# A change to a kernel

A Trainium2 kernel in raw Bass for eight cores. Each change is traced through the code before it is run; then its result is given, and at the end why.

## The inputs

From the reference program:

~~~python
D_MODEL = 1024
BATCH = 1
SEQ = 2048
DEPTH = 1
CHUNK = 64
CONV_WIDTH = 3
D_CONV = D_MODEL
CONV_GROUPS = 16
HEAD_DIM = 64
N_Q_HEADS = 16
N_KV_HEADS = 2
GQA_GROUP = N_Q_HEADS // N_KV_HEADS
D_ATTN = N_Q_HEADS * HEAD_DIM
D_KV = N_KV_HEADS * HEAD_DIM
WINDOW = 128
WINDOW_CHUNKS = WINDOW // CHUNK
RMS_EPS = 1e-6
NEG_INF = -1e30
SPLIT_SIZES = (D_CONV, D_CONV, D_CONV, D_CONV,
               D_ATTN, D_KV, D_KV, D_ATTN,
               D_MODEL, D_MODEL)
SPLIT_POINTS = tuple(int(v) for v in np.cumsum(SPLIT_SIZES)[:-1])
D_IN_PROJ = int(sum(SPLIT_SIZES))
kernel_name = "hybrid_shortconv_swa_sink_gated_merge"
_drawn_inputs = setup_inputs
def setup_inputs(seed: int = 0) -> dict:
    key = jax.random.key(seed)
    ks = jax.random.split(key, 10)
    x = jax.random.normal(ks[0], (BATCH, SEQ, D_MODEL), jnp.float32)
    norm_pre = 1.0 + 0.05 * jax.random.normal(ks[1], (DEPTH, D_MODEL), jnp.float32)
    w_in = jax.random.normal(ks[2], (DEPTH, D_MODEL, D_IN_PROJ), jnp.float32) * D_MODEL ** -0.5
    conv_w = jax.random.normal(ks[3], (DEPTH, CONV_WIDTH, D_CONV), jnp.float32) * CONV_WIDTH ** -0.5
    sinks = 0.5 * jax.random.normal(ks[4], (DEPTH, N_Q_HEADS), jnp.float32)
    w_proj_a = jax.random.normal(ks[5], (DEPTH, D_CONV, D_MODEL), jnp.float32) * D_CONV ** -0.5
    w_proj_b = jax.random.normal(ks[6], (DEPTH, D_ATTN, D_MODEL), jnp.float32) * D_ATTN ** -0.5
    w_out = jax.random.normal(ks[7], (DEPTH, D_MODEL, D_MODEL), jnp.float32) * D_MODEL ** -0.5
    norm_post = 1.0 + 0.05 * jax.random.normal(ks[8], (DEPTH, D_MODEL), jnp.float32)
    return {"x": x, "norm_pre": norm_pre, "w_in": w_in, "conv_w": conv_w, "sinks": sinks,
            "w_proj_a": w_proj_a, "w_proj_b": w_proj_b, "w_out": w_out, "norm_post": norm_post}
def setup_inputs(seed=0):
    import zlib
    import numpy as np
    out = dict(_drawn_inputs(seed))
    spreads = {}
    factors = {'sinks': 8.0}
    for name, (base, spread) in spreads.items():
        noise = np.random.default_rng([zlib.crc32(name.encode()), seed]).standard_normal(out[name].shape)
        drawn = base * np.exp(spread * noise) if base else spread * noise
        out[name] = __import__('jax').numpy.asarray(drawn.astype(out[name].dtype))
    for name, factor in factors.items():
        out[name] = (out[name] * factor).astype(out[name].dtype)
    return out
~~~

## The kernel

This version passes the check below. Parts that the changes do not touch are left out, as marked.

~~~python
from contextlib import ExitStack
import numpy as np
import concourse.bass as bass
from concourse import mybir
CORES = 8
P = 128
D = 1024
KT = D // P
SEQ = 2048
T = SEQ // CORES
NT = T // P
CHUNK = 64
NC = T // CHUNK
HALO = CHUNK
TH = HALO + T
HD = 64
NH = 16
GROUPS = 2
PAIRS = NH // 2
CW = 3
TC = T + CW - 1
SCALE = HD ** -0.5
EPS = 1e-6
NEG = -1e30
WIDE = 512
NWIDE = D // WIDE
PIECE = 1024
RAW, RING = 5, 8
HEAD_JOBS = 6
HEAD_COLS = HEAD_JOBS * P
HEAD_PIECES = KT * HEAD_COLS // PIECE
HEAD_PARTS = [(0, 0, 2 * P), (None, 2 * P, HEAD_COLS)] + [(k, k * HEAD_COLS, (k + 1) * HEAD_COLS) for k in range(1, KT)]
HEAD_AT = [0]
for tile, begin, end in HEAD_PARTS:
    HEAD_AT.append(HEAD_AT[-1] + (tile is not None) * TH + end - begin + (tile == 0) * KT)
HEAD_SPLITS = []
for k in range(KT):
    for begin, end in ((0, 2 * P), (2 * P, HEAD_COLS)) if k < 2 else ((0, HEAD_COLS),):
        HEAD_SPLITS.append((k, begin, end))
SPLIT_PART = [max(n for n, (_, begin, _) in enumerate(HEAD_PARTS) if begin <= k * HEAD_COLS + at) for k, at, _ in HEAD_SPLITS]
SUMS_BESIDE = {HEAD_SPLITS[-4]: (0,), HEAD_SPLITS[-2]: (1,), HEAD_SPLITS[-1]: (2, 3)}
SPLITS_OF = [sum(part <= n for part in SPLIT_PART) for n in range(len(HEAD_PARTS))]
STAGE = 7 * PIECE // 2 + KT
RAW_AT = STAGE + D
GATE_PIECES = (HEAD_PIECES + 1, HEAD_PIECES + 2)
FIRST_RING = HEAD_PIECES + 3
RAW_FIRST = [sum(at < RAW_AT + (slot + 1) * PIECE for at in HEAD_AT[:-1]) * (RAW_AT + slot * PIECE < HEAD_AT[-1])
             for slot in range(RAW)]
WARM = 10
CHANNEL_MAJOR = ("q", "zb", "xa", "c", "za", "b")
CHUNKS = (
    [("kvq", 0)]
    + [(kind, 0) for kind in ("zb", "xa", "c", "za", "b")]
    + [(kind, 1) for kind in ("xa", "c", "za", "b", "q", "zb")]
    + [(kind, c) for c in range(NWIDE) for kind in ("ga", "pa")]
    + [(kind, c) for c in range(NWIDE) for kind in ("gb", "pb")]
)
TOKEN_MAJOR = ("ga", "pa", "gb", "pb")
JOBS, FIRST_JOB, PIECES = [], [], []
for chunk, (kind, at) in enumerate(CHUNKS):
    first = len(PIECES)
    FIRST_JOB.append(len(JOBS))
    if kind == "kvq":
        JOBS += [("v", 0, first, 0), ("k", 0, first, 1)] + [("q", n, first, n) for n in range(4)]
        PIECES += [chunk] * HEAD_PIECES
    elif kind in TOKEN_MAJOR:
        JOBS += [(kind, (at, t), first, t) for t in range(NT)]
        PIECES += [chunk] * 4
    else:
        JOBS += [(kind, at * 4 + n, first, n) for n in range(4)]
        PIECES += [chunk] * 4
FIRST_JOB.append(len(JOBS))
JOB = {(kind, tile): j for j, (kind, tile, _, _) in enumerate(JOBS)}
OUT_PIECE = len(PIECES)
PIECES += [len(CHUNKS)] * 4 + [len(CHUNKS) + 1] * 4
NPIECES = len(PIECES)
BLOCKS = [(HALO + t * P, HALO + (t + 1) * P) for t in range(NT)] + [(0, HALO)]
JOB_BANKS = 4
TURN_BANK, SCORE_BANK, VALUE_BANK = 4, 5, 6
EARLY_BANKS = (0, 1, 2, 3, VALUE_BANK, VALUE_BANK + 1, TURN_BANK, SCORE_BANK)
EARLY = HEAD_JOBS
JOB_BANK = [EARLY_BANKS[j] if j < len(EARLY_BANKS) else (j - EARLY) % JOB_BANKS for j in range(len(JOBS))]
DRAINED_WITH = [j + (kind in CHANNEL_MAJOR and n % 2 == 0) for j, (kind, _, _, n) in enumerate(JOBS)]
RELEASE = [(JOB_BANK[last], sum(DRAINED_WITH[i] == i and JOB_BANK[i] == JOB_BANK[last] for i in range(last + 1)))
           for last in DRAINED_WITH]
SIDE_BY_SIDE = {jobs[0]: jobs for jobs in (range(0, EARLY), range(EARLY, EARLY + 2))}
NORM_JOB, NORM_AFTER = EARLY, EARLY + 2
MEAN_JOB = 4
MEAN_AFTER = EARLY + 1
SQUARES = [(k, k + 1) for k in range(KT)]
ROWS_AT = {28: 0, 36: 1}
DRAINED_BESIDE = {j: [] for j in range(EARLY)}
DRAINED_BESIDE.update((j, [j]) for j in range(EARLY, len(JOBS)))
DRAINED_BESIDE[NORM_JOB] = [0, 1]
SPLIT_BESIDE = {**DRAINED_BESIDE, NORM_JOB: [], 1: [3], 3: [5], 8: [1]}
TURN_V_AFTER = 10
PAIR_STEPS = [tuple(j + n for n in (0, 1, 2, 3, 4, 6, 7)) for j in (13, 20, 28, 35)] + [
    tuple(JOB["q", 4] + n for n in steps) for steps in
    ((2, 3, 4, 5, 6, 8, 9), (5, 6, 7, 8, 8, 10, 11), (8, 9, 10, 11, 11, 12, 13), (10, 11, 12, 13, 13, 14, 15))]
VALUE_STEPS = [tuple(PAIR_STEPS[s][-1] + n for n in steps) for s, steps in ((1, (0, 1, 3)), (3, (0, 1, 3)))] + [
    (PAIR_STEPS[5][-1] + 1, PAIR_STEPS[5][-1] + 2, PAIR_STEPS[5][-1] + 3),
    (PAIR_STEPS[7][-1], PAIR_STEPS[7][-1] + 1, PAIR_STEPS[7][-1] + 2)]
VALUES_BEFORE_SCORES = [sum(values[0] < step[0] for values in VALUE_STEPS) for step in PAIR_STEPS]
SCORES_BEFORE_VALUES = [sum(step[0] <= values[0] for step in PAIR_STEPS) for values in VALUE_STEPS]
SCORES_AFTER, MAX_AT, EXP_AT, SUM_AT, PROBS_AT, TURN_AFTER, TURNED_AT = (
    {j: s for s, j in enumerate(step)} for step in zip(*PAIR_STEPS))
VALUES_AFTER, ATTENDED_AT, UB_AT = ({j: i for i, j in enumerate(step)} for step in zip(*VALUE_STEPS))
GATES = [(kind, tile) for kind, tile, _, n in JOBS if kind in ("za", "zb") and n % 2 == 1]
FIRST_COUNTS = {1: (4, 0, 0, 0, 0, 0), 2: (3, 1, 0, 0)}
HI_COUNTS = {4: (1, 2, 1, 0), 2: (2, 2)}
LO_COUNTS = {4: (0, 2, 1, 1), 2: (1, 3)}
def splits(counts):
    beside = {j: [] for j in range(len(JOBS))}
    for chunk in range(1, len(CHUNKS) + 1):
        pieces = [p for p in range(NPIECES) if PIECES[p] == chunk]
        jobs = range(FIRST_JOB[chunk - 1], FIRST_JOB[chunk])
        for j, n in zip(jobs, FIRST_COUNTS.get(chunk, counts[len(jobs)] if len(jobs) in counts else ())):
            beside[j] += pieces[:n]
            pieces = pieces[n:]
    return beside
HI_BESIDE = splits(HI_COUNTS)
LO_BESIDE = splits(LO_COUNTS)
def build_program():
    nc = bass.Bass("TRN2", target_bir_lowering=False)
    f32, f32r = mybir.dt.float32, mybir.dt.float32r
    ACT, ALU, AX = mybir.ActivationFunctionType, mybir.AluOpType, mybir.AxisListType
    def dram(name, shape, kind="ExternalInput"):
        return nc.dram_tensor(name, shape, f32, kind=kind).ap()
    head = [dram(f"head{n}", [P, HEAD_AT[n + 1] - HEAD_AT[n]]) for n in range(len(HEAD_PARTS))]
    x_own = dram("x_own", [NT, P, D])
    pieces = dram("pieces", [NPIECES - HEAD_PIECES, P, PIECE])
    small = dram("small", [P, CW * KT + PAIRS + 1])
    norm_post = dram("norm_post", [1, D])
    out = dram("out", [NT, P, D], kind="ExternalOutput")
    ctx = ExitStack()
    def sb(name, shape, dt=f32):
        return ctx.enter_context(nc.sbuf_tensor(name, shape, dt))
    def sem(name):
        return ctx.enter_context(nc.semaphore(name))
    early = sb("early", [P, RAW_AT + RAW * PIECE])
    w_raw = early[:, RAW_AT:].rearrange("p (r n) -> p r n", r=RAW)
    w_hi, w_lo = sb("w_hi", [P, RING, PIECE], f32r), sb("w_lo", [P, RING, PIECE], f32r)
    h_hi, h_lo = sb("h_hi", [P, KT, TH], f32r), sb("h_lo", [P, KT, TH], f32r)
    ua_hi, ua_lo = sb("ua_hi", [P, KT, T], f32r), sb("ua_lo", [P, KT, T], f32r)
    m_hi, m_lo = ua_hi, ua_lo
    ub_hi, ub_lo = sb("ub_hi", [P, KT, T], f32r), sb("ub_lo", [P, KT, T], f32r)
    queries = sb("queries", [P, 4, NC, P], f32r)
    keys = sb("keys", [P, GROUPS, 2, TH], f32r)
    v_hi, v_lo = sb("v_hi", [P, NC, P], f32r), sb("v_lo", [P, NC, P], f32r)
    probs = sb("probs", [P, 2, NC, P])
    pt_hi, pt_lo = sb("pt_hi", [P, GROUPS, NC, P], f32r), sb("pt_lo", [P, GROUPS, NC, P], f32r)
    gate_b = sb("gate_b", [P, KT, T])
    gate_raw = gate_b[:, :, :].rearrange("p k n -> p (k n)").rearrange("p (r n) -> p r n", n=PIECE)
    y = gate_b[:, :, :].rearrange("p k n -> p (k n)").rearrange("p (t d) -> p t d", t=NT)
    stage = early[:, 0:STAGE]
    gpre = early[:, 0:KT]
    def xt(k, n=1):
        at = HEAD_AT[[tile for tile, _, _ in HEAD_PARTS].index(k)] + (k == 0) * KT
        return early[:, at:at + n * TH]
    def head_raw(c):
        k, begin, end = HEAD_SPLITS[c]
        n = SPLIT_PART[c]
        at = HEAD_AT[n + 1] - HEAD_PARTS[n][2] + k * HEAD_COLS
        return early[:, at + begin:at + end]
    def head_split(ring, c):
        k, begin, end = HEAD_SPLITS[c]
        return ring[:, 0:HEAD_PIECES, :].rearrange("p r n -> p (r n)")[:, k * HEAD_COLS + begin:k * HEAD_COLS + end]
    v_turned, k_normed = stage[:, 0:TH], stage[:, TH:2 * TH]
    xa_s = stage[:, 0:4 * TC].rearrange("p (k n) -> p k n", k=4)
    cx = stage[:, 4 * TC:8 * TC].rearrange("p (k n) -> p k n", k=4)
    conv = stage[:, 8 * TC:8 * TC + 4 * T].rearrange("p (k n) -> p k n", k=4)
    merged = stage[:, 0:NT * D].rearrange("p (t d) -> p t d", t=NT)
    part_b = stage[:, NT * D:NT * (D + WIDE)].rearrange("p (t n) -> p t n", t=NT)
    gates = sb("gates", [P, 4, T])
    tanh_wide = gates[:, :, :].rearrange("p k n -> p (k n)").rearrange("p (t n) -> p t n", t=NT)
    x_rows = sb("x_rows", [P, NT, D])
    gpost = early[:, STAGE:RAW_AT]
    consts = sb("consts", [P, CW * KT + PAIRS + 1])
    taps = consts[:, 0:CW * KT].rearrange("p (w k) -> p w k", w=CW)
    sink = consts[:, CW * KT:CW * KT + PAIRS]
    halo_mask = consts[:, CW * KT + PAIRS:]
    nsink = sb("nsink", [P, PAIRS])
    mhalf = sb("mhalf", [P, len(BLOCKS)])
    x_ms, x_rstd, half_rstd = (sb(n, [P, len(BLOCKS)]) for n in ("x_ms", "x_rstd", "half_rstd"))
    row_squares = x_rows[:, :, :].rearrange("p t d -> p (t d)")
    last_squares = gates[:, :, :].rearrange("p k n -> p (k n)")
    row_sums = row_squares[:, 0:TH]
    def squares_of(k, n):
        at = row_squares[:, k * TH:(k + n) * TH] if k < KT - 2 else last_squares[:, (k - KT + 2) * TH:(k - KT + 2 + n) * TH]
        return at
    rstd, rstd2 = sb("rstd", [P, TH]), sb("rstd2", [P, TH])
    q_scale, q_nscale, top = (sb(n, [P, NC]) for n in ("q_scale", "q_nscale", "top"))
    ident = sb("ident", [P, P])
    twin = sb("twin", [P, 2, P])
    mx, negm, esum, esink, den, rden = (sb(n, [P, NC]) for n in ("mx", "negm", "esum", "esink", "den", "rden"))
    out_sq = sb("out_sq", [P, NT * NWIDE + 1])
    out_ms, out_rstd = sb("out_ms", [P, NT]), sb("out_rstd", [P, NT])
    bank = ctx.enter_context(nc.psum_tensor("bank", [P, 8, WIDE], f32))
    gate_raw_loaded = [sem(f"gate_raw_loaded{n}") for n in range(len(GATE_PIECES))]
    raw_loaded = [sem(f"raw_loaded{n}") for n in range(RAW)]
    head_hi_ready, head_lo_ready = sem("head_hi_ready"), sem("head_lo_ready")
    head_loaded = [sem(f"head_loaded{n}") for n in range(len(HEAD_PARTS))]
    rows_loaded = [sem(f"rows_loaded{n}") for n in range(NT)]
    consts_loaded, gpost_loaded = map(sem, ("consts_loaded", "gpost_loaded"))
    pool_set, ident_ready, twin_ready, nsink_ready = map(sem, ("pool_set", "ident_ready", "twin_ready", "nsink_ready"))
    xsq_done, sums_added, means_done, xms_ready, xrs_ready, rstd_spread, rstd_ready, rstd2_ready = map(
        sem, ("xsq_done", "sums_added", "means_done", "xms_ready", "xrs_ready", "rstd_spread", "rstd_ready", "rstd2_ready"))
    hhi_ready, hlo_ready = map(sem, ("hhi_ready", "hlo_ready"))
    whi_ready, wlo_ready = sem("whi_ready"), sem("wlo_ready")
    job_done = sem("job_done")
    bank_free = [sem(f"bank_free{n}") for n in range(8)]
    khi_ready, klo_ready, vT_done, vhi_ready, vlo_ready = map(
        sem, ("khi_ready", "klo_ready", "vT_done", "vhi_ready", "vlo_ready"))
    qhi_ready, tanh_ready, gate_ready = map(sem, ("qhi_ready", "tanh_ready", "gate_ready"))
    tap2_done, tap1_done, conv_done, gated_ready, tanh_normed = map(
        sem, ("tap2_done", "tap1_done", "conv_done", "gated_ready", "tanh_normed"))
    uahi_ready, ualo_ready = sem("uahi_ready"), sem("ualo_ready")
    scores_done, low_copied, scores_added, masked, max_ready, top_ready, negm_ready, exp_done = map(
        sem, ("scores_done", "low_copied", "scores_added", "masked", "max_ready", "top_ready", "negm_ready", "exp_done"))
    den_ready, rden_ready, probs_ready, pT_done, pthi_ready, ptlo_ready = map(
        sem, ("den_ready", "rden_ready", "probs_ready", "pT_done", "pthi_ready", "ptlo_ready"))
    values_done, attended, ubhi_ready, ublo_ready = map(sem, ("values_done", "attended", "ubhi_ready", "ublo_ready"))
    msum_ready, mT_done, mhi_ready, mlo_ready = map(sem, ("msum_ready", "mT_done", "mhi_ready", "mlo_ready"))
    rows_done, osq_done, oms_added, ors_ready, y_ready, res_added = map(
        sem, ("rows_done", "osq_done", "oms_added", "ors_ready", "y_ready", "res_added"))
    stored = sem("stored")
    def out_bank(t, begin, end):
        if (t, begin, end) == OUT_PARTS[-1]:
            return bank[:, TURN_BANK, 0:end - begin]
        c = begin // WIDE
        return bank[:, OUT_BANK[t][c], begin - c * WIDE:end - c * WIDE]
    def f(ap):
        return ap.bitcast(f32)
    def raw_slot(p):
        return RAW - 1 if p == HEAD_PIECES else (p - FIRST_RING) % RAW
    def raw_turn(p):
        return sum(raw_slot(o) == raw_slot(p) for o in (HEAD_PIECES, *range(FIRST_RING, p + 1)))
    def raw_of(p):
        return gate_raw[:, GATE_PIECES.index(p), :] if p in GATE_PIECES else w_raw[:, raw_slot(p), :]
    def raw_signal(p):
        if p in GATE_PIECES:
            return gate_raw_loaded[GATE_PIECES.index(p)], 16
        return raw_loaded[raw_slot(p)], 16 * raw_turn(p)
    def wlo_count(p):
        return p + 1 - HEAD_PIECES
    def job_bank(j):
        return bank[:, JOB_BANK[j], :]
    def pair_banks(j, n):
        return bank[:, JOB_BANK[j] - 1:JOB_BANK[j] + 1, TC - n:TC]
    def drained(j):
        return bank_free[RELEASE[j][0]], RELEASE[j][1]
    def frees(j):
        return bank_free[RELEASE[j][0]]
    def twice(ap):
        return ap.unsqueeze(1).to_broadcast([P, 2, ap.shape[1]])
    def piece_tile(ring, first, k, columns, wide=WIDE):
        per = PIECE // wide
        at = k % per * wide
        return ring[:, (first + k // per) % RING, at + columns.start:at + columns.stop]
    OUT_PARTS = [(0, 0, WIDE), (0, WIDE, D), (1, 0, WIDE), (1, WIDE, WIDE + WIDE // 2), (1, WIDE + WIDE // 2, D)]
    STORED_PARTS = [(t, begin, begin + WIDE) for t in range(NT) for begin in range(0, D, WIDE)]
    OUT_BANK = ((VALUE_BANK, VALUE_BANK + 1), (JOB_BANK[-4], JOB_BANK[-3]))
# ... lines 263 to 266 left out
    with ctx, nc.Block() as block:
        @block.sync
        def _(sp):
            def load(p):
                if p in GATE_PIECES:
                    pass
                elif raw_turn(p) == 1 and RAW_FIRST[raw_slot(p)]:
                    sp.wait_ge(head_lo_ready, SPLITS_OF[RAW_FIRST[raw_slot(p)] - 1])
                    sp.wait_ge(xsq_done, RAW_FIRST[raw_slot(p)] - 1)
                elif raw_turn(p) > 1:
                    sp.wait_ge(wlo_ready, wlo_count(p - RAW if p >= FIRST_RING + RAW else HEAD_PIECES))
                sp.dma_start(raw_of(p), pieces[p - HEAD_PIECES]).then_inc(raw_signal(p)[0], 16)
# ... lines 279 to 296 left out
        def _(pe):
            def three(dst, stationary, moving, first, last):
                (s_hi, s_lo), (v_hi_, v_lo_) = stationary, moving
                for n, (s, v) in enumerate(((s_hi, v_hi_), (s_hi, v_lo_), (s_lo, v_hi_))):
                    mm = nc.tensor.matmul(dst, s, v, start=first and n == 0, stop=last and n == 2)
                return mm
            def channel_tile(j, k, tokens):
                first, n = JOBS[j][2:]
                if n == 0 and k % 2 == 0:
                    pe.wait_ge(wlo_ready, wlo_count(first + k // 2))
                cols = slice(n * P, (n + 1) * P)
                return three(job_bank(j)[:, 0:tokens.stop - tokens.start], [piece_tile(w, first, k, cols) for w in (w_hi, w_lo)],
                             [h[:, k, tokens] for h in (h_hi, h_lo)], k == 0, k == KT - 1)
            def channel_job(j, tokens):
                for k in range(KT):
                    mm = channel_tile(j, k, tokens)
                mm.then_inc(job_done, 1)
            def channel_jobs(jobs, tokens):
                for k in range(KT):
                    for j in jobs:
                        mm = channel_tile(j, k, tokens)
                        if k == KT - 1:
                            mm.then_inc(job_done, 1)
            def head_tile(j, k):
                at = k * HEAD_COLS + j * P
                tokens = slice(0 if j < 2 else TH - TC, TH)
                return (job_bank(j)[:, 0:tokens.stop - tokens.start],
                        [w[:, 0:HEAD_PIECES, :].rearrange("p r n -> p (r n)")[:, at:at + P] for w in (w_hi, w_lo)],
                        [h[:, k, tokens] for h in (h_hi, h_lo)])
# ... lines 326 to 340 left out
            def token_job(j, first, t, halves, at):
                for k in range(KT):
                    if t == 0 and k % 2 == 0:
                        pe.wait_ge(wlo_ready, wlo_count(first + k // 2))
                    mm = three(job_bank(j), [u[:, k, at + t * P:at + (t + 1) * P] for u in halves],
                               [piece_tile(w, first, k, slice(0, WIDE)) for w in (w_hi, w_lo)], k == 0, k == KT - 1)
                mm.then_inc(job_done, 1)
            def values_turned():
                pe.wait_ge(*drained(JOB["v", 0]))
                pe.wait_ge(*drained(EARLY + 1))
                for c in range(NC):
                    mm = nc.tensor.transpose(bank[:, TURN_BANK, c * P:(c + 1) * P],
                                             v_turned[:, c * CHUNK:(c + 2) * CHUNK], ident[:, :])
                mm.then_inc(vT_done, 1)
            def scores(s):
                pe.wait_ge(*drained(JOB["q", s]))
                pe.wait_ge(klo_ready, 1)
                if s:
                    pe.wait_ge(scores_added, s)
# ... lines 360 to 368 left out
            def probs_turned(s):
                pe.wait_ge(probs_ready, s + 1)
                if s:
                    pe.wait_ge(ptlo_ready, s)
                else:
                    pe.wait_ge(vlo_ready, 1)
                for c in range(NC):
                    mm = nc.tensor.transpose(bank[:, TURN_BANK, c * P:(c + 1) * P], probs[:, s % 2, c, :], ident[:, :])
                mm.then_inc(pT_done, 1)
            def values(i):
                pe.wait_ge(ptlo_ready, 2 * i + 2)
                if i:
                    pe.wait_ge(attended, i)
                else:
                    for j in range(JOB_BANKS, EARLY):
                        pe.wait_ge(*drained(j))
                pe.wait_ge(scores_added, SCORES_BEFORE_VALUES[i])
                for c in range(NC):
                    mm = three(values_bank[:, c, :, :], [v[:, c, :] for v in (v_hi, v_lo)],
                               [pt[:, :, c, :] for pt in (pt_hi, pt_lo)], True, True)
                mm.then_inc(values_done, 1)
            def merged_turned(c, t):
                n = c * NT + t
                pe.wait_ge(msum_ready, n + 1)
                if n >= 2:
                    pe.wait_ge(mlo_ready, n - 1)
                for k in range(4):
                    at = c * WIDE + k * P
                    mm = nc.tensor.transpose(bank[:, TURN_BANK + n % 2, k * P:(k + 1) * P],
                                             merged[:, t, at:at + P], ident[:, :])
                mm.then_inc(mT_done, 1)
            def row_means():
                pe.wait_ge(sums_added, 4)
                for n, (begin, end) in enumerate(BLOCKS):
                    mm = nc.tensor.matmul(bank[0:end - begin, TURN_BANK, TH + 2 * n:TH + 2 * n + 2], row_sums[:, begin:end],
                                          mhalf[:, 0:2], start=True, stop=True)
                mm.then_inc(means_done, 1)
            def norm_spread():
                pe.wait_ge(xrs_ready, 1)
                pe.wait_ge(*drained(EARLY - 1))
                for n, (begin, end) in enumerate(BLOCKS):
                    mm = nc.tensor.matmul(bank[:, VALUE_BANK, begin:end], x_rstd[:, n:n + 1].to_broadcast([P, P]),
                                          ident[:, 0:end - begin], start=True, stop=True)
                pe.wait_ge(twin_ready, 1)
                for n in range(2):
                    mm = nc.tensor.matmul(bank[:, VALUE_BANK, TH + n:TH + NC:2], twin[:, n, :], x_rstd[:, 0:NT],
                                          start=True, stop=True)
                mm.then_inc(rstd_spread, 1)
# ... lines 417 to 419 left out
            for j, (kind, tile, first, n) in enumerate(JOBS):
# ... lines 421 to 442 left out
                if j == NORM_AFTER:
                    norm_spread()
                if j == TURN_V_AFTER:
                    values_turned()
                if j in TURN_AFTER:
# ... lines 448 to 456 left out
            def out_part(t, begin, end, half):
                c = begin // WIDE
                for k in range(half * 4, half * 4 + 4):
                    p = OUT_PIECE + half * 4 + c * 2 + k % 4 // 2
                    pe.wait_ge(wlo_ready, wlo_count(p))
                    pe.wait_ge(mlo_ready, half * NT + t + 1)
                    at = k % 2 * WIDE - c * WIDE
                    cols = slice(at + begin, at + end)
                    mm = three(out_bank(t, begin, end), [m[:, k, t * P:(t + 1) * P] for m in (m_hi, m_lo)],
                               [w[:, p % RING, cols] for w in (w_hi, w_lo)], k == 0, k == KT - 1)
                return mm
# ... lines 468 to 480 left out
        def _(act):
            A = nc.scalar
            def head_hi(c):
                A.activation(head_split(w_hi, c), head_raw(c), ACT.Copy).then_inc(head_hi_ready, 1)
            def split_hi(p):
                act.wait_ge(*raw_signal(p))
                if p >= RING:
                    act.wait_ge(job_done, FIRST_JOB[PIECES[p - RING] + 1])
                A.activation(w_hi[:, p % RING, :], raw_of(p), ACT.Copy).then_inc(whi_ready, 1)
            def copy_low(s):
                act.wait_ge(scores_done, s + 1)
                if s >= 2:
                    act.wait_ge(pT_done, s - 1)
                A.activation(pair_probs[:, s % 2, :, :, :], scores_banks[:, :, :, 1, :], ACT.Copy).then_inc(low_copied, 1)
            def exponentials(s):
                act.wait_ge(negm_ready, s + 1)
                for c in range(NC):
                    A.activation(probs[:, s % 2, c, :], probs[:, s % 2, c, :], ACT.Exp, bias=negm[:, c:c + 1],
                                 scale=q_scale[:, c:c + 1], accum_out=esum[:, c:c + 1])
                A.activation(esink[:, :], negm[:, :], ACT.Exp, bias=sink[:, s:s + 1]).then_inc(exp_done, 1)
            def probabilities(s):
                act.wait_ge(rden_ready, s + 1)
                for c in range(NC):
                    i_ = A.activation(probs[:, s % 2, c, :], probs[:, s % 2, c, :], ACT.Copy, scale=rden[:, c:c + 1])
                i_.then_inc(probs_ready, 1)
            def probs_hi(s):
                act.wait_ge(pT_done, s + 1)
                if s >= 2:
                    act.wait_ge(values_done, s // 2)
                A.activation(pt_hi[:, s % 2, :, :].rearrange("p c n -> p (c n)"), bank[:, TURN_BANK, :],
                             ACT.Copy).then_inc(pthi_ready, 1)
            def ub_high(i):
                act.wait_ge(attended, i + 1)
                A.activation(ub_hi[:, 2 * i:2 * i + 2, :], gate_b[:, 2 * i:2 * i + 2, :], ACT.Copy,
                             scale=0.5).then_inc(ubhi_ready, 1)
            def merged_hi(c, t):
                n = c * NT + t
                act.wait_ge(mT_done, n + 1)
                A.activation(m_hi[:, c * 4:c * 4 + 4, t * P:(t + 1) * P],
                             bank[:, TURN_BANK + n % 2, :].rearrange("p (k n) -> p k n", n=P), ACT.Copy,
                             scale=0.5).then_inc(mhi_ready, 1)
            def x_squares(n):
                k, end = SQUARES[n]
                A.activation(squares_of(k, end - k), xt(k, end - k), ACT.Square).then_inc(xsq_done, 1)
            def norm_forms():
                A.activation(q_scale[:, :], bank[:, VALUE_BANK, TH:TH + NC], ACT.Copy, scale=SCALE)
                A.activation(q_nscale[:, :], bank[:, VALUE_BANK, TH:TH + NC], ACT.Copy, scale=-SCALE)
                A.activation(half_rstd[:, :], x_rstd[:, :], ACT.Copy, scale=0.5)
                A.activation(rstd2[:, :], bank[:, VALUE_BANK, 0:TH], ACT.Square).then_inc(rstd2_ready, 1)
# ... lines 530 to 580 left out
            for j, (kind, tile, first, n) in enumerate(JOBS):
# ... lines 582 to 587 left out
                if j in UB_AT:
                    ub_high(UB_AT[j])
                if j == TURN_V_AFTER + 1:
                    act.wait_ge(vT_done, 1)
                    A.activation(v_hi[:, :, :].rearrange("p c n -> p (c n)"), bank[:, TURN_BANK, :],
                                 ACT.Copy).then_inc(vhi_ready, 1)
                before, at_before = JOBS[j - 1][0:2]
                ahead = int(before in ("b", "c") and at_before % 2 == 1)
                for p in HI_BESIDE[j][:ahead]:
                    split_hi(p)
                if before == "c" and at_before % 2 == 1:
                    act.wait_ge(*drained(j - 1))
                    if at_before >= 4:
                        act.wait_ge(ualo_ready, (at_before - 4) // 2 + 1)
                    for i in (at_before - 1, at_before):
                        A.activation(conv[:, i % 4, :], cx[:, i % 4, CW - 1:], ACT.Copy,
                                     scale=taps[:, CW - 1, i:i + 1]).then_inc(tap2_done, 1)
                if before == "b" and at_before % 2 == 1:
                    act.wait_ge(*drained(j - 1))
                    A.activation(ua_hi[:, at_before - 1:at_before + 1, :], conv[:, at_before % 4 - 1:at_before % 4 + 1, :],
                                 ACT.Copy, scale=0.5).then_inc(uahi_ready, 1)
                if kind == "pb" and tile == (1, 0):
                    merged_hi(0, 1)
                if kind == "gb" and tile == (1, 0):
                    merged_hi(0, 0)
                for p in HI_BESIDE[j][ahead:]:
                    split_hi(p)
                if j == NORM_JOB:
                    act.wait_ge(rstd_spread, 1)
                    A.activation(rstd[:, :], bank[:, VALUE_BANK, 0:TH], ACT.Copy).then_inc(rstd_ready, 1)
                if j == NORM_JOB + 1:
                    norm_forms()
                if j in PROBS_AT:
                    probabilities(PROBS_AT[j])
                for d in SPLIT_BESIDE[j]:
                    act_part(d, *JOBS[d][0:2])
            for p in range(OUT_PIECE + 4, NPIECES):
                split_hi(p)
                if p == OUT_PIECE + 5:
                    merged_hi(1, 0)
            merged_hi(1, 1)
            for n, (t, begin, end) in enumerate(OUT_PARTS):
                act.wait_ge(rows_done, n + 1)
                A.activation(merged[:, t, begin:end], out_bank(t, begin, end), ACT.Square, scale=D ** -0.5,
                             accum_out=out_sq[:, n:n + 1]).then_inc(osq_done, 1)
        @block.vector
        def _(dve):
            V = nc.vector
            def head_lo(c):
                dve.wait_ge(head_hi_ready, c + 1)
                V.tensor_tensor(head_split(w_lo, c), head_raw(c), f(head_split(w_hi, c)), ALU.subtract).then_inc(head_lo_ready, 1)
            def split_lo(p):
                dve.wait_ge(whi_ready, wlo_count(p))
                V.tensor_tensor(w_lo[:, p % RING, :], raw_of(p), f(w_hi[:, p % RING, :]),
                                ALU.subtract).then_inc(wlo_ready, 1)
            def maxima(s, step):
                if step == 0:
                    dve.wait_ge(low_copied, s + 1)
                    V.tensor_tensor(pair_probs[:, s % 2, :, :, :], scores_banks[:, :, :, 0, :], pair_probs[:, s % 2, :, :, :],
                                    ALU.add).then_inc(scores_added, 1)
                elif step == 1:
                    dve.wait_ge(scores_added, s + 1)
                    V.tensor_scalar(probs[:, s % 2, 0, 0:CHUNK], probs[:, s % 2, 0, 0:CHUNK], halo_mask, None,
                                    ALU.add).then_inc(masked, 1)
                    dve.wait_ge(masked, s + 1)
                    V.tensor_reduce(mx[:, :], probs[:, s % 2, :, :], AX.X, ALU.max).then_inc(max_ready, 1)
                elif step == 2:
                    dve.wait_ge(max_ready, s + 1)
                    V.tensor_tensor(top[:, :], mx[:, :], q_nscale[:, :], ALU.mult).then_inc(top_ready, 1)
                else:
                    dve.wait_ge(nsink_ready, 1)
                    dve.wait_ge(top_ready, s + 1)
                    V.tensor_scalar(negm[:, :], top[:, :], nsink[:, s:s + 1], None, ALU.min).then_inc(negm_ready, 1)
            def sums(s, step):
                if step == 0:
                    dve.wait_ge(exp_done, s + 1)
                    V.tensor_tensor(den[:, :], esum[:, :], esink[:, :], ALU.add).then_inc(den_ready, 1)
                else:
                    dve.wait_ge(den_ready, s + 1)
                    V.reciprocal(rden[:, :], den[:, :]).then_inc(rden_ready, 1)
            def probs_lo(s):
                dve.wait_ge(pthi_ready, s + 1)
                V.tensor_tensor(pt_lo[:, s % 2, :, :].rearrange("p c n -> p (c n)"), bank[:, TURN_BANK, :],
                                f(pt_hi[:, s % 2, :, :]).rearrange("p c n -> p (c n)"), ALU.subtract).then_inc(ptlo_ready, 1)
            def attend(i):
                dve.wait_ge(values_done, i + 1)
                dve.wait_ge(gate_ready, GATES.index(("zb", 2 * i + 1)) + 1)
                for g in range(GROUPS):
                    r = slice(g * HD, (g + 1) * HD)
                    gate = gate_b[r, 2 * i:2 * i + 2, :].rearrange("p a (c n) -> p c a n", n=CHUNK)
                    got = values_bank[r, :, g, :].rearrange("p c (a n) -> p c a n", a=2)
                    i_ = V.tensor_tensor(gate, got, gate, ALU.mult)
                i_.then_inc(attended, 1)
            def ub_low(i):
                dve.wait_ge(ubhi_ready, i + 1)
                V.scalar_tensor_tensor(ub_lo[:, 2 * i:2 * i + 2, :], gate_b[:, 2 * i:2 * i + 2, :], 0.5,
                                       f(ub_hi[:, 2 * i:2 * i + 2, :]), ALU.mult, ALU.subtract).then_inc(ublo_ready, 1)
            def convolve(last):
                for i in (last - 1, last):
                    dve.wait_ge(tap2_done, i + 1)
                    V.scalar_tensor_tensor(conv[:, i % 4, :], cx[:, i % 4, 1:1 + T], taps[:, 1, i:i + 1], conv[:, i % 4, :],
                                           ALU.mult, ALU.add).then_inc(tap1_done, 1)
                for i in (last - 1, last):
                    dve.wait_ge(tap1_done, i + 1)
                    V.scalar_tensor_tensor(conv[:, i % 4, :], cx[:, i % 4, 0:T], taps[:, 0, i:i + 1], conv[:, i % 4, :],
                                           ALU.mult, ALU.add).then_inc(conv_done, 1)
            def ua_low(i):
                dve.wait_ge(uahi_ready, i // 2 + 1)
                V.scalar_tensor_tensor(ua_lo[:, i - 1:i + 1, :], conv[:, i % 4 - 1:i % 4 + 1, :], 0.5,
                                       f(ua_hi[:, i - 1:i + 1, :]), ALU.mult, ALU.subtract).then_inc(ualo_ready, 1)
            def merged_lo(c, t):
                n = c * NT + t
                dve.wait_ge(mhi_ready, n + 1)
                V.scalar_tensor_tensor(m_lo[:, c * 4:c * 4 + 4, t * P:(t + 1) * P],
                                       bank[:, TURN_BANK + n % 2, :].rearrange("p (k n) -> p k n", n=P), 0.5,
                                       f(m_hi[:, c * 4:c * 4 + 4, t * P:(t + 1) * P]), ALU.mult,
                                       ALU.subtract).then_inc(mlo_ready, 1)
            def x_mean():
                dve.wait_ge(means_done, 1)
                means = bank[:, TURN_BANK, TH:TH + 2 * len(BLOCKS)].rearrange("p (n w) -> p n w", w=2)[:, :, 0]
                V.tensor_scalar(x_ms[:, 0:NT], means[:, 0:NT], -2.0 / D, EPS, ALU.mult, ALU.add).then_inc(xms_ready, 1)
                V.tensor_scalar(x_ms[0:HALO, NT:], means[0:HALO, NT:], -2.0 / D, EPS, ALU.mult, ALU.add).then_inc(xms_ready, 1)
            def sum_squares(step):
                tiles = (4, 6, 8, 8)[step]
                dve.wait_ge(xsq_done, [end for _, end in SQUARES].index(tiles) + 1)
                if step:
                    dve.wait_ge(sums_added, step)
                pair, half = row_squares[:, 0:2 * TH], row_squares[:, TH:2 * TH]
                if step < 3:
                    V.tensor_tensor(pair, pair, squares_of(tiles - 2, 2), ALU.add).then_inc(sums_added, 1)
                else:
                    V.tensor_tensor(row_sums, row_sums, half, ALU.add).then_inc(sums_added, 1)
            def first_part(j, kind, tile):
                if kind in ("q", "ga", "gb") or DRAINED_WITH[j] != j:
                    return
                n = JOBS[j][3]
                pair = slice(n - 1, n + 1)
                dve.wait_ge(job_done, j + 1)
                if kind == "v":
                    dve.wait_ge(rstd_ready, 1)
                    V.tensor_tensor(v_turned[:, :], job_bank(j)[:, 0:TH], rstd[:, :], ALU.mult).then_inc(frees(j), 1)
                elif kind == "k":
                    V.tensor_tensor(k_normed[:, :], job_bank(j)[:, 0:TH], rstd[:, :], ALU.mult).then_inc(frees(j), 1)
                elif kind in ("zb", "za"):
                    before = [gate for gate, _ in GATES[:GATES.index((kind, tile))]]
                    if before and before[-1] == "za":
                        dve.wait_ge(gated_ready, before.count("za"))
                    elif before:
                        dve.wait_ge(gate_ready, len(before))
                    V.tensor_tensor(gates[:, 2:4, :], pair_banks(j, T), twice(rstd[:, HALO:]), ALU.mult).then_inc(frees(j), 1)
                elif kind == "xa":
                    dve.wait_ge(rstd2_ready, 1)
                    V.tensor_tensor(xa_s[:, pair, :], pair_banks(j, TC), twice(rstd2[:, TH - TC:]), ALU.mult).then_inc(frees(j), 1)
                elif kind == "c":
                    dve.wait_ge(*drained(JOB["xa", tile]))
                    V.tensor_tensor(cx[:, pair, :], pair_banks(j, TC), xa_s[:, pair, :], ALU.mult).then_inc(frees(j), 1)
                elif kind == "b":
                    dve.wait_ge(gated_ready, tile // 2 + 1)
                    V.tensor_tensor(conv[:, pair, :], pair_banks(j, T), conv[:, pair, :], ALU.mult).then_inc(frees(j), 1)
                else:
                    c, t = tile
                    cols = slice(c * WIDE, (c + 1) * WIDE)
                    if kind == "pa":
                        dve.wait_ge(tanh_normed, c * NT + t + 1)
                        V.scalar_tensor_tensor(merged[:, t, cols], tanh_wide[:, t, :], x_rstd[:, t:t + 1], job_bank(j),
                                               ALU.add, ALU.mult).then_inc(frees(j), 1)
                    else:
                        dve.wait_ge(*drained(JOB["gb", tile]))
                        V.scalar_tensor_tensor(part_b[:, t, :], tanh_wide[:, t, :], 1.0, job_bank(j),
                                               ALU.add, ALU.mult).then_inc(frees(j), 1)
                        dve.wait_ge(*drained(j))
                        V.tensor_tensor(merged[:, t, cols], merged[:, t, cols], part_b[:, t, :],
                                        ALU.add).then_inc(msum_ready, 1)
            def second_part(j, kind, tile):
                if DRAINED_WITH[j] != j:
                    return
                if kind == "k":
                    dve.wait_ge(khi_ready, 1)
                    for g in range(GROUPS):
                        r = slice(g * HD, (g + 1) * HD)
                        for half in range(2):
                            i_ = V.tensor_tensor(keys[half * HD:(half + 1) * HD, g, 1, :], k_normed[r, :],
                                                 f(keys[r, g, 0, :]), ALU.subtract)
                    i_.then_inc(klo_ready, 1)
                elif kind == "q":
                    q = pair_banks(j, T).rearrange("p b (c n) -> p b c n", n=CHUNK)
                    for a in range(2):
                        r, cols = slice(a * HD, (a + 1) * HD), slice(a * CHUNK, (a + 1) * CHUNK)
                        pair = slice(tile % 4 - 1, tile % 4 + 1)
                        dve.wait_ge(qhi_ready, tile // 2 * 2 + a + 1)
                        i_ = V.tensor_tensor(queries[(1 - a) * HD:(2 - a) * HD, pair, :, cols], q[r],
                                             f(queries[r, pair, :, cols]), ALU.subtract)
                    i_.then_inc(frees(j), 1)
                elif kind in ("zb", "za"):
                    dve.wait_ge(tanh_ready, GATES.index((kind, tile)) + 1)
                    V.scalar_tensor_tensor(gate_b[:, tile - 1:tile + 1, :] if kind == "zb" else gates[:, 2:4, :], gates[:, 0:2, :],
                                           1.0, gates[:, 2:4, :], ALU.add, ALU.mult).then_inc(gate_ready, 1)
                elif kind == "c":
                    convolve(tile)
            def third_part(j, kind, tile):
                if kind != "za" or tile % 2 == 0:
                    return
                dve.wait_ge(gate_ready, GATES.index((kind, tile)) + 1)
                dve.wait_ge(conv_done, tile + 1)
                pair = slice(tile % 4 - 1, tile % 4 + 1)
                V.tensor_tensor(conv[:, pair, :], conv[:, pair, :], gates[:, 2:4, :], ALU.mult).then_inc(gated_ready, 1)
            for c, (k, begin, _) in enumerate(HEAD_SPLITS):
                if begin == 0:
                    dve.wait_ge(hhi_ready, k + 1)
                    V.scalar_tensor_tensor(h_lo[:, k, :], xt(k), gpre[:, k:k + 1], f(h_hi[:, k, :]), ALU.mult,
                                           ALU.subtract).then_inc(hlo_ready, 1)
                head_lo(c)
                if HEAD_SPLITS[c] in SUMS_BESIDE:
                    for step in SUMS_BESIDE[HEAD_SPLITS[c]]:
                        sum_squares(step)
            dve.wait_ge(consts_loaded, 16)
            V.tensor_scalar(nsink[:, :], sink, -1.0, None, ALU.mult).then_inc(nsink_ready, 1)
            for j, (kind, tile, first, n) in enumerate(JOBS):
                if j == MEAN_JOB:
                    x_mean()
                if j in MAX_AT:
                    maxima(MAX_AT[j], 0)
                if j in SUM_AT:
                    sums(SUM_AT[j], 0)
                before = SPLIT_BESIDE.get(j - 1, [])
                for d in before:
                    if JOBS[d][0] == "q":
                        second_part(d, *JOBS[d][0:2])
                if j in UB_AT:
                    ub_low(UB_AT[j])
                for p in LO_BESIDE[j][:1]:
                    split_lo(p)
                if j in SUM_AT:
                    sums(SUM_AT[j], 1)
                if j in MAX_AT:
                    maxima(MAX_AT[j], 1)
                if j in TURNED_AT and kind in CHANNEL_MAJOR:
                    probs_lo(TURNED_AT[j])
                for p in LO_BESIDE[j][1:]:
                    split_lo(p)
                if j in TURNED_AT and kind in TOKEN_MAJOR:
                    probs_lo(TURNED_AT[j])
                if j in ATTENDED_AT:
                    attend(ATTENDED_AT[j])
                if j > 1 and JOBS[j - 2][0] == "b" and JOBS[j - 2][1] % 2 == 1:
                    ua_low(JOBS[j - 2][1])
                if kind == "pb" and tile == (1, 0):
                    merged_lo(0, 0)
                for d in before:
                    if JOBS[d][0] != "q":
                        second_part(d, *JOBS[d][0:2])
                if j in MAX_AT:
                    maxima(MAX_AT[j], 2)
                for d in before:
                    third_part(d, *JOBS[d][0:2])
                if j in MAX_AT:
                    maxima(MAX_AT[j], 3)
                for d in DRAINED_BESIDE[j]:
                    first_part(d, *JOBS[d][0:2])
                if j == TURN_V_AFTER + 5:
                    dve.wait_ge(vhi_ready, 1)
                    V.tensor_tensor(v_lo[:, :, :].rearrange("p c n -> p (c n)"), bank[:, TURN_BANK, :],
                                    f(v_hi[:, :, :]).rearrange("p c n -> p (c n)"), ALU.subtract).then_inc(vlo_ready, 1)
                if kind == "pb" and tile == (1, 0):
                    merged_lo(0, 1)
            for p in range(OUT_PIECE + 4, NPIECES):
                split_lo(p)
                if p == OUT_PIECE + 5:
                    merged_lo(1, 0)
                if p == OUT_PIECE + 6:
                    merged_lo(1, 1)
            dve.wait_ge(gpost_loaded, 16)
            for n, (t, begin, end) in enumerate(OUT_PARTS):
                first = [part[0] for part in OUT_PARTS].index(t)
                last = n + 1 == len(OUT_PARTS) or OUT_PARTS[n + 1][0] != t
                dve.wait_ge(osq_done, n + 1)
                if n == first + 1:
                    V.tensor_scalar(out_ms[:, t:t + 1], out_sq[:, first:n], out_sq[:, n:n + 1], EPS, ALU.add,
                                    ALU.add).then_inc(oms_added, 1)
                elif n > first:
                    dve.wait_ge(oms_added, n - t - 1)
                    V.tensor_tensor(out_ms[:, t:t + 1], out_ms[:, t:t + 1], out_sq[:, n:n + 1], ALU.add).then_inc(oms_added, 1)
                V.tensor_tensor(y[:, t, begin:end], out_bank(t, begin, end), gpost[:, begin:end], ALU.mult).then_inc(y_ready, 1)
                if last:
                    dve.wait_ge(ors_ready, t + 1)
                    dve.wait_ge(rows_loaded[t], 16)
                    dve.wait_ge(y_ready, n + 1)
                    for t_, begin, end in STORED_PARTS:
                        if t_ == t:
                            V.scalar_tensor_tensor(x_rows[:, t, begin:end], y[:, t, begin:end], out_rstd[:, t:t + 1],
                                                   x_rows[:, t, begin:end], ALU.mult, ALU.add).then_inc(res_added, 1)
        @block.gpsimd
        def _(pool):
            G = nc.gpsimd
            G.memset(x_ms[:, :], 1.0).then_inc(pool_set, 1)
            G.memset(mhalf[:, :], -0.5).then_inc(pool_set, 1)
            G.memset(ident[:, :], 0.0).then_inc(pool_set, 1)
            pool.wait_ge(pool_set, 3)
            G.affine_select(out=ident[:, :], in_=ident[:, :], compare_op=ALU.not_equal, fill=1.0, base=0,
                            pattern=[[-1, P]], channel_multiplier=1).then_inc(ident_ready, 1)
            pool.wait_ge(ident_ready, 1)
            G.tensor_copy(twin[:, :, :].rearrange("p r (a n) -> p r a n", a=2),
                          ident[:, :].rearrange("p (r n) -> p r n", r=2).unsqueeze(2).to_broadcast([P, 2, 2, CHUNK])
                          ).then_inc(twin_ready, 1)
            pool.wait_ge(xms_ready, 2)
            G.tensor_tensor(x_rstd[:, :], x_ms[:, :], mhalf[:, :], ALU.pow).then_inc(xrs_ready, 1)
            for t in range(NT):
                pool.wait_ge(oms_added, sum(part[0] <= t for part in OUT_PARTS) - t - 1)
                G.tensor_tensor(out_rstd[:, t:t + 1], out_ms[:, t:t + 1], mhalf[:, 0:1], ALU.pow).then_inc(ors_ready, 1)
    return nc
def lay_out(inputs):
    a = {name: np.asarray(value, dtype=np.float32) for name, value in inputs.items()}
    w_in = a["w_in"][0]
    widths = (D, D, D, D, D, GROUPS * HD, GROUPS * HD, D, D, D)
    starts = np.cumsum((0,) + widths)
    xa, b, c, za, q, k, v, zb, ga, gb = (w_in[:, s:s + n] for s, n in zip(starts, widths))
    q = q.reshape(D, GROUPS, PAIRS // 2, 2 * HD).transpose(0, 2, 1, 3).reshape(D, D)
    zb = zb.reshape(D, GROUPS, NH // GROUPS, HD).transpose(0, 2, 1, 3).reshape(D, D)
    pb = a["w_proj_b"][0].reshape(GROUPS, NH // GROUPS, HD, D).transpose(1, 0, 2, 3).reshape(D, D)
    by_kind = {"q": q, "zb": zb, "xa": xa, "c": c, "za": za, "b": b, "ga": ga, "gb": gb,
               "pa": a["w_proj_a"][0], "pb": pb, "out": a["w_out"][0]}
    def cut(w):
        per = PIECE // w.shape[1]
        return list(w.reshape(-1, per, P, w.shape[1]).transpose(0, 2, 1, 3).reshape(-1, P, PIECE))
    laid = []
    for kind, at in CHUNKS:
        if kind != "kvq":
            laid += cut(by_kind[kind][:, at * WIDE:(at + 1) * WIDE])
    for half in range(2):
        for at in range(NWIDE):
            laid += cut(by_kind["out"][half * WIDE:(half + 1) * WIDE, at * WIDE:(at + 1) * WIDE])
    pieces = np.ascontiguousarray(np.stack(laid))
    kvq = np.concatenate([v, k, q[:, 0:4 * P]], axis=1).reshape(KT, P, HEAD_COLS).transpose(1, 0, 2).reshape(P, KT * HEAD_COLS)
    def by_partition(vector):
        return vector.reshape(-1, P).T
    heads = a["sinks"][0].reshape(GROUPS, PAIRS // 2, 2).transpose(1, 0, 2).reshape(PAIRS, 2)
    vectors = [by_partition(a["conv_w"][0, w]) for w in range(CW)]
    vectors.append(np.repeat(heads.T, CHUNK, axis=0))
    x = a["x"].reshape(SEQ, D)
    padded = np.concatenate([np.zeros((HALO, D), np.float32), x])
    maps = []
    for core in range(CORES):
        mask = np.full((P, 1), NEG if core == 0 else 0.0, np.float32)
        own = padded[core * T:core * T + TH].T.reshape(KT, P, TH).transpose(1, 0, 2)
        head = [np.concatenate(([] if k is None else [own[:, k]]) + [kvq[:, begin:end]], axis=1)
                for k, begin, end in HEAD_PARTS]
        head[0] = np.concatenate([by_partition(a["norm_pre"][0]), head[0]], axis=1)
        maps.append({
            **{f"head{n}": np.ascontiguousarray(part) for n, part in enumerate(head)},
            "x_own": np.ascontiguousarray(x[core * T:(core + 1) * T].reshape(NT, P, D)),
            "pieces": pieces,
            "small": np.ascontiguousarray(np.concatenate(vectors + [mask], axis=1)),
            "norm_post": np.ascontiguousarray(a["norm_post"]),
        })
    return maps
def kernel(x, norm_pre, w_in, conv_w, sinks, w_proj_a, w_proj_b, w_out, norm_post):
    from concourse.bass_utils import run_bass_kernel_spmd
    maps = lay_out({"x": x, "norm_pre": norm_pre, "w_in": w_in, "conv_w": conv_w, "sinks": sinks,
                    "w_proj_a": w_proj_a, "w_proj_b": w_proj_b, "w_out": w_out, "norm_post": norm_post})
    res = run_bass_kernel_spmd(build_program(), maps, core_ids=list(range(CORES)))
    return np.concatenate([res.results[core]["out"].reshape(T, D) for core in range(CORES)]).reshape(1, SEQ, D)
~~~

## The check

Each version is built for the chip and then run in the instruction-level simulator with its race detector on. The run must end, and the outputs must be finite and agree with the reference within bounds. A version can fail by a data race, a semaphore race, a deadlock, NaN or inf, wrong values, a read of memory that it has not written, or a refusal by the build. The simulator fills memory that was never written with NaN and refuses most reads of bytes that still belong to an earlier tile.

## Change 1, to the kernel above

~~~diff
--- before.py
+++ after.py
@@ -92,7 +92,7 @@
 DRAINED_BESIDE = {j: [] for j in range(EARLY)}
 DRAINED_BESIDE.update((j, [j]) for j in range(EARLY, len(JOBS)))
 DRAINED_BESIDE[NORM_JOB] = [0, 1]
-SPLIT_BESIDE = {**DRAINED_BESIDE, NORM_JOB: [], 1: [3], 3: [5], 8: [1]}
+SPLIT_BESIDE = {**DRAINED_BESIDE, NORM_JOB: [], 1: [3], 3: [5], 8: [], 9: [1, 9]}
 TURN_V_AFTER = 10
 PAIR_STEPS = [tuple(j + n for n in (0, 1, 2, 3, 4, 6, 7)) for j in (13, 20, 28, 35)] + [
     tuple(JOB["q", 4] + n for n in steps) for steps in
@@ -844,7 +844,7 @@
                     maxima(MAX_AT[j], 3)
                 for d in DRAINED_BESIDE[j]:
                     first_part(d, *JOBS[d][0:2])
-                if j == TURN_V_AFTER + 5:
+                if j == TURN_V_AFTER + 7:
                     dve.wait_ge(vhi_ready, 1)
                     V.tensor_tensor(v_lo[:, :, :].rearrange("p c n -> p (c n)"), bank[:, TURN_BANK, :],
                                     f(v_hi[:, :, :]).rearrange("p c n -> p (c n)"), ALU.subtract).then_inc(vlo_ready, 1)
~~~

### Trace

1. The diff, hunk by hunk.
 - Hunk 1: `SPLIT_BESIDE` gets `8: []` and `9: [1, 9]`. Job 1 (`k`) moves its ACT part from iteration 8 to 9 and its DVE `second_part` from iteration 9 to 10. Touched: `k_normed`, `keys`, `khi_ready`, `klo_ready`.
 - Hunk 2: the `v_lo` subtraction moves from DVE iteration 15 to 17. Touched: PSUM bank 4 (`TURN_BANK`), `v_hi`, `v_lo`, `vlo_ready`.

2. Job numbers: 0 `v`, 1 `k`, 2-5 `q`, 6-9 `zb`, 10-13 `xa`, 14-17 `c`, 18-21 `za`. `DRAINED_WITH[1]` is 1 and `DRAINED_WITH[9]` is 9, so both entries of `[1, 9]` act. Job 8 never had an entry of its own here, so none is lost. Job 7 keeps `[7]`. Each of jobs 1, 7 and 9 is split exactly once.

3. Does hunk 1 form a cycle? DVE iteration 9 now has `before = []` and runs `first_part(9)`, waiting for `job_done` 10 and `gate_ready` 1. The latter comes from `second_part(7)` in iteration 8, after `tanh_ready` 1. ACT iteration 9 runs part 1, then part 9. `act_part` is partly left out, but its input `k_normed` is written in DVE iteration 6. DVE iteration 10 then waits for `khi_ready` 1 and `tanh_ready` 2, both from ACT iteration 9. No printed wait runs backwards.

4. Is `klo_ready` late for PE? `scores(0)` is at 13 and does `pe.wait_ge(klo_ready, 1)`. DVE reaches the increment in iteration 10, after waits on work up to job 9. Before then PE needs earlier bank releases and weight pieces, among others, but not `klo_ready`. `second_part(1)` increments no `bank_free`, so the `RELEASE` counts keep their order.

5. Does `k_normed` survive one iteration longer? It is `stage` columns 320:640. `xa_s` is columns 0:1032; its first write is `first_part(11)`, columns 0:516, and the next is `first_part(13)`, columns 516:1032. `first_part(10)` returns because `DRAINED_WITH[10]` is 11. ACT's read is covered by `dve.wait_ge(khi_ready, 1)` in iteration 10. `cx` starts at 1032, `conv` at 2064, and the raw slots lie beyond `STAGE`, so nothing else in the printed code lands there.

6. What orders DVE's own read in `second_part(1)` before DVE's write in `first_part(11)`? Before the change, `first_part(9)` followed the read, ACT's tanh followed `first_part(9)`, and `second_part(9)` waited for it. Now the read comes after `first_part(9)`. The later write waits for `job_done` 12 and `rstd2_ready`. PE job 11 needs bank 1 (freed in iteration 6) and chunk-2 pieces split beside jobs 6 and 7. No semaphore chain therefore passes through the completion of this read.

7. Is that a race? Both instructions are on VectorE, and `second_part(9)` lies between them. The Trainium skill (VectorE, on the DRAIN) says that the next op does not start until the pipe empties, and warns that this does not make a read-after-write safe. Here the pair is a read followed by a write, in a strict FIFO queue. The earlier op has consumed its input once its pipe is empty. The kernel does guard similar pairs, as in `dve.wait_ge(gate_ready, len(before))` before refilling `gates[:, 2:4]`, so a strict detector could object. This remains the open risk.

8. The split of `keys`: `k_normed[r]` and `keys[r, g, 0]` start on the same quadrant, 0 or 64. The operands are unchanged.

9. Hunk 2: who writes bank 4 between 15 and 17? `values_turned` fills it at 10. The next printed full-bank writer is `probs_turned(0)`: `PAIR_STEPS[0]` is 13, 14, 15, 16, 17, 19, 20, so PE turns at 19, after `pe.wait_ge(vlo_ready, 1)`. The `scores` body is partly left out. Its result has to feed `maxima(0, 0)` in DVE iteration 14, before even the old `v_lo` read at 15; a score bank equal to 4 would have destroyed the turned values already. Jobs from 8 on use banks 0-3.

10. Does the later increment block anything? DVE iteration 17 runs `first_part(17)`, waiting for `job_done` 18, then `v_lo`. PE job 17 needs no `vlo_ready`; only the turn at 19 does. `sums(0, ...)` in iteration 16 waits for `exp_done`, from ACT iteration 15. `probs_hi` reads bank 4 only after `pT_done`, which follows `vlo_ready`. `values(0)` comes later on PE, which has already waited for `vlo_ready`. This closes without collision or deadlock.

11. Weighing: values, counts and capacities are untouched, and no wait cycle appears. The riskiest access is the `xa_s` write of `first_part(11)` over `k_normed`. ACT's side is closed by `dve.wait_ge(khi_ready, 1)`, while DVE's side rests only on VectorE's queue order. The forecast is a pass, with a reported data race on that pair as the main alternative.

Verdict before the run: it passes the check (chance of passing: 60 in 100).

### Result

The version failed with a data race.

~~~text
RaceCondition: Single-core race (core 0)
WRITE(early) without proper synchronization with prior op READ(early) which is DVE instruction #44, but this WRITE is only synchronized with DVE instructions through #42.
Prior Instruction I-3085 : DVE TensorTensor out=[dt.float32r@keys_set+82240:[[1280, 64], [1, 320]]] in=[dt.float32@early_set+320:[[9736, 64], [1, 320]], dt.float32@keys_set:[[1280, 64], [1, 320]]] op=AluOpType.subtract 
Current Instruction I-3096 : DVE TensorTensor out=[dt.float32@early_set:[[9736, 128], [1, 516]]] in=[dt.float32@bank_set:[[4096, 128], [512, 2], [1, 258]], dt.float32@rstd2_set+62:[[320, 128], [0, 2], [1, 258]]] op=AluOpType.mult  update:S[bank_free1]++1
~~~

## Trying a fix

Step 6 found this: instruction #44, `second_part(1)` reading `early_set+320`, has no chain to `first_part(11)` writing columns 0:516, ordered only through #42. The `9: [1, 9]` entry removed it. The write must wait for `klo_ready`, which the last of the four subtractions raises; both moves stay.

~~~diff
--- before.py
+++ after.py
@@ -737,4 +737,5 @@
                     V.tensor_tensor(gates[:, 2:4, :], pair_banks(j, T), twice(rstd[:, HALO:]), ALU.mult).then_inc(frees(j), 1)
                 elif kind == "xa":
+                    dve.wait_ge(klo_ready, 1)
                     dve.wait_ge(rstd2_ready, 1)
                     V.tensor_tensor(xa_s[:, pair, :], pair_banks(j, TC), twice(rstd2[:, TH - TC:]), ALU.mult).then_inc(frees(j), 1)
~~~

`klo_ready` reaches 1 when the last key subtraction of DVE iteration 10 completes, behind #44 in the same in-order queue, so the write of `first_part(11)` is then ordered. The increment precedes the wait in program order, so no cycle arises, and no count or space changes. The remaining risk is a second race hidden by the first, such as one in left-out PE or ACT lines around the later `v_lo` read of bank 4. Chance of passing: 90 in 100.

The patched version passed the check.

The run confirms that the wait orders the `xa_s` writes after the reads of `k_normed`, and the check found no second fault; the patched version was not run on a chip. The patch cures the fault. It keeps both moves and supplies the chain that the detector found missing. By the model of held instructions used below, `second_part(9)` already keeps the read and the write apart on a chip, so there the wait may add no order. The later `v_lo` read passed only together with the other hunk. No other printed place needs mending.

## Why change 1 failed

The rule comes from the detector: on VectorE a later write needs, after an earlier VectorE read of the same bytes, an explicit drain in between or a semaphore chain from the completion of that read, or of a compute instruction behind that read in its engine's queue. In the passing kernel `first_part(9)` followed the read, ACT's tanh used its result, and `second_part(9)` waited for `tanh_ready` 2. That wait also covered the read. The lines of `act_part` that link the two are left out, but the message agrees with them: counted from 1, DVE instruction #42 is `first_part(9)`, and #43 to #46 are the four subtractions behind it.

Chip: the Trainium skill calls VectorE strict FIFO, adds that a next op which is not held starts earlier, and gives measured cases of stale data for a read after a write. By its model of held instructions, `second_part(9)` is held: it starts on quadrant 0 after a subtraction on quadrant 2, so the read has finished before it starts. Harm is unlikely, on a model and not a run.

The trace in hindsight. Step 7 went wrong. Step 6 had already reached the cause: "No semaphore chain therefore passes through the completion of this read." Step 7 then let "a strict FIFO queue" and the drain stand in for the missing wait, and step 11 forecast a pass on that. How the detector treats two VectorE instructions was assumed.

The printed code shows the rule. `dve.wait_ge(gate_ready, len(before))` guards the same kind of pair, a DVE read of `gates[:, 2:4, :]` followed by a DVE write, and `dve.wait_ge(masked, s + 1)` and `dve.wait_ge(tap1_done, i + 1)` guard DVE after DVE as well. Step 7 quoted the first of these and still left it as something a detector "could" want.

Step 7 also states the drain without its limit: a next op that is not held starts earlier. Step 5 is wrong that nothing else printed lands on `k_normed`: `merged` is `stage[:, 0:NT * D]`, columns 0 to 2047, and the `pa` jobs write it, though much later and without bearing on this fault. The trace named no second fault, and the patched version passed with the later `v_lo` read in it.

To carry over. When an instruction is moved past others on its own engine, find for each later overwrite of its inputs a semaphore wait fed by its completion or by that of a compute instruction or a drain behind it in the same queue, as `klo_ready` is for #44, or, where the overwrite is on the same engine, an explicit drain in between; for this checker, queue order on VectorE does not count, even for write after read.
